# A change to a kernel

A Trainium2 kernel in Tile. Each change is traced through the code before it is run; then its result is given, and at the end why.

## The inputs

From the reference program:

~~~python
D_MODEL = 1024
BATCH = 1
SEQ = 512
DEPTH = 1
HEAD_DIM = D_MODEL // 16
NSA_HEADS = 6
NSA_KV_GROUPS = 2
NSA_HPG = NSA_HEADS // NSA_KV_GROUPS
CMP_BLOCK = 32
CMP_STRIDE = 16
CMP_HIDDEN = 2 * HEAD_DIM
SLC_BLOCK = 64
SLC_TOPN = 16
WINDOW = 512
NSA_QBLOCK = 64
FORCE_BONUS = 1000.0
NEG_BIG = -1e30
LB_FLOOR = 1e-30
SB_HEADS = 4
SB_QBLOCK = 128
HG_HEADS = 6
HG_KDIM = HEAD_DIM
HG_VDIM = HEAD_DIM
HG_CHUNK = 64
NUM_BUCKETS = 32
MAX_DISTANCE = 128
D_NSA = NSA_HEADS * HEAD_DIM
D_KV = NSA_KV_GROUPS * HEAD_DIM
D_SB = SB_HEADS * HEAD_DIM
D_HG = HG_HEADS * HG_VDIM
D_MIX = D_NSA + D_SB + D_HG
N_GATES = NSA_HEADS * 3
SPLIT_SIZES = (D_NSA, D_KV, D_KV, D_KV, D_KV, D_KV, D_KV, N_GATES, D_NSA,
               D_SB, D_SB, D_SB, D_SB,
               HG_HEADS * HG_KDIM, HG_HEADS * HG_KDIM, D_HG, D_HG)
D_IN = sum(SPLIT_SIZES)
ALPHA = (2 * DEPTH) ** 0.25
OUT_INIT_SCALE = (8 * DEPTH) ** -0.25
LN_EPS = 1e-5
RMS_EPS = 1e-6
_drawn_inputs = setup_inputs
def setup_inputs(seed: int = 0) -> dict:
    key = jax.random.key(seed)
    ks = jax.random.split(key, 13)
    def nrm(k, shape, scale):
        return jax.random.normal(k, shape, jnp.float32) * scale
    x = nrm(ks[0], (BATCH, SEQ, D_MODEL), 1.0)
    w_in = nrm(ks[1], (DEPTH, D_MODEL, D_IN), D_MODEL ** -0.5)
    cmp_pos = nrm(ks[2], (DEPTH, CMP_BLOCK, HEAD_DIM), 0.1)
    w_ck1 = nrm(ks[3], (DEPTH, CMP_BLOCK * HEAD_DIM, CMP_HIDDEN), (CMP_BLOCK * HEAD_DIM) ** -0.5)
    w_ck2 = nrm(ks[4], (DEPTH, CMP_HIDDEN, HEAD_DIM), CMP_HIDDEN ** -0.5)
    w_cv1 = nrm(ks[5], (DEPTH, CMP_BLOCK * HEAD_DIM, CMP_HIDDEN), (CMP_BLOCK * HEAD_DIM) ** -0.5)
    w_cv2 = nrm(ks[6], (DEPTH, CMP_HIDDEN, HEAD_DIM), CMP_HIDDEN ** -0.5)
    hg_lb = nrm(ks[7], (DEPTH, HG_HEADS * HG_KDIM), 0.5)
    hg_norm_w = 1.0 + nrm(ks[8], (DEPTH, D_HG), 0.05)
    w_out = nrm(ks[9], (DEPTH, D_MIX, D_MODEL), D_MIX ** -0.5 * OUT_INIT_SCALE)
    ln_g = 1.0 + nrm(ks[10], (DEPTH, D_MODEL), 0.05)
    ln_b = nrm(ks[11], (DEPTH, D_MODEL), 0.02)
    rel_bias = nrm(ks[12], (NUM_BUCKETS, NSA_HEADS), 0.5)
    return {'x': x, 'w_in': w_in, 'cmp_pos': cmp_pos, 'w_ck1': w_ck1, 'w_ck2': w_ck2,
            'w_cv1': w_cv1, 'w_cv2': w_cv2, 'hg_lb': hg_lb, 'hg_norm_w': hg_norm_w,
            'w_out': w_out, 'ln_g': ln_g, 'ln_b': ln_b, 'rel_bias': rel_bias}
def setup_inputs(seed=0):
    import zlib
    import numpy as np
    out = dict(_drawn_inputs(seed))
    spreads = {}
    factors = {'cmp_pos': 8.0,
     'w_ck1': 5.583,
     'w_ck2': 6.102,
     'hg_norm_w': 6.71,
     'ln_b': 2.835,
     'rel_bias': 4.85}
    for name, (base, spread) in spreads.items():
        noise = np.random.default_rng([zlib.crc32(name.encode()), seed]).standard_normal(out[name].shape)
        drawn = base * np.exp(spread * noise) if base else spread * noise
        out[name] = jnp.asarray(drawn.astype(out[name].dtype))
    for name, factor in factors.items():
        out[name] = (out[name] * factor).astype(out[name].dtype)
    return out
~~~

## The kernel

This version passes the check below. Parts that the changes do not touch are left out, as marked.

~~~python
import math
import types
import numpy as np
import concourse.bass as bass
import concourse.tile as tile
from concourse import bacc, mybir
from concourse.bass_utils import run_bass_kernel_spmd
F32 = mybir.dt.float32
F32R = mybir.dt.float32r
U8 = mybir.dt.uint8
AF = mybir.ActivationFunctionType
ALU = mybir.AluOpType
AX = mybir.AxisListType
PSUM = bass.MemoryType.PSUM
DRAM = bass.MemoryType.DRAM
P = 128
S = 512
DM = 1024
KT = DM // P
NT = S // P
HD = 64
NSA_H, SB_H, HG_H = 6, 4, 6
HPG = 3
NCMP = 31
BIG = 1e30
ALPHA = 2.0 ** 0.25
LN_EPS = 1e-5
RMS_EPS = 1e-6
LB_FLOOR = 1e-30
OFF = dict(q=0, kc=384, vc=512, ks=640, vs=768, kw=896, vw=1024, g=1152, nz=1170, sq=1554, sk=1810,
           sv=2066, sz=2322, hq=2578, hf=2962, hi=3346, hz=3730)
GROUPS = dict(
    hf0=((OFF["hf"], 256),),
    hf1=((OFF["hf"] + 256, 128), (OFF["hq"], 128)),
    hq=((OFF["hq"] + 128, 256),),
    hi=((OFF["hi"], 256),),
    hi_sv=((OFF["hi"] + 256, 128), (OFF["sv"], 128)),
    sq=((OFF["sq"], 256),),
    sk=((OFF["sk"], 256),),
    sv_vs=((OFF["sv"] + 128, 128), (OFF["vs"], 128)),
    q=((OFF["q"], 64), (OFF["q"] + 192, 64), (OFF["q"] + 64, 64), (OFF["q"] + 256, 64)),
    q_kc=((OFF["q"] + 128, 64), (OFF["q"] + 320, 192)),
    vc_ks=((OFF["vc"], 256),),
    kw_sz=((OFF["kw"], 128), (OFF["sz"], 128)),
    vw_g_hz=((OFF["vw"], 146), (OFF["hz"], 128)),
    hz=((OFF["hz"] + 128, 256),),
    sz_nz=((OFF["sz"] + 128, 128), (OFF["nz"], 128)),
    nz=((OFF["nz"] + 128, 256),),
)
ORDER = (
    "x Lhf1 hf1 Lhq 3*hf1 2*hq Lhi_sv 2*hq p1 Lhi 4*hi_sv p1 2*hi Lsq 2*hi const 2*p1 p0 3*p1 p0 sq p1 sq p0 2*sq p0 "
    "p1 sk p0 sk Lsk p0 sv_vs p0 sk p2 s1 p0 s1 s0 s1 sv_vs p2 Lsv_vs p2 sk 2*p2 s0 p2 s0 s2 2*s3 p2 sv_vs s3 s1 s3 "
    "sv_vs v3 s2 v3 p2 q Lq p0 v3 s2 s0 q 2*v1 Lq_kc q_kc v1 q s2 q v2 q_kc v2 Lvc_ks 2*q_kc 2*vc_ks v2 p2 v0 2*vc_ks "
    "Lkw_sz v0 ck kw_sz v0 2*kw_sz Lvw_g_hz ckf kw_sz cv 4*vw cvf c0 c1 3*n0 n1 2*n0 n2 3*n1 Lhz 2*w0 n2 3*hz 2*n2 "
    "3*n4 n2 n1 w0 n3 n4 w1 n3 hz n3 n4 sz_nz n5 w1 n3 w1 n3 w2 Lsz_nz 2*w2 2*n5 3*n6 w3 n6 w3 n6 2*n5 w3 3*w4 f1 w5 "
    "4*n7 w5 sz_nz w5 n7 n8 w6 n9 w6 2*n8 n10 w6 sz_nz n8 4*n9 n8 sz_nz n10 m4 w7 f0 n10 2*w7 f2 w8 n11 2*w8 w9 n11 "
    "2*w9 n11 n10 n11 m3 n11 nz n10 w10 Lnz 2*w10 w11 nz w11 nz 2*o0 nz w11 2*o0 4*o1 end "
)
BUFS = dict(at=3, g2=33, kkp=4, ma=2, mb=4, nb=2, p0=1, p5=4, psa=3, psc=1, raw=3, sa=8, sb=6, ta=8, tb=10, ti=1, w=16)
SPLITS = dict(ck=(0, 1), cv=(0, 1), hf1=(1, 1), hq=(1, 3))
FROM_DRAM = ('sq', 'sk', 'q', 'q_kc', 'o0', 'o2', 'o4', 'o6')
ENGINES = dict(q1='v', cl='p', e20='v', e21='p', hq='v', hs='v', hv0='v', hv2='a', k1='a', kb0='p', kb1='p', kb2='p', kd0='v',
    kt='v', mz0='v', mz1='v', mz2='p', mz3='p', mz4='v', nw0='v', qs0='p', qs1='v', qs2='p', tmpta='a', tmptb='v', z3='v')
POOL_TILES = (1, 3)
LN_VECTOR = ((0, 1), (2, 0), (2, 1))
WARM = 8
LEVELS = (64, 32, 16, 8, 4, 2, 1)
PLAIN = 32
GELU_C = math.sqrt(2.0 / math.pi)
def order():
    for t in ORDER.split():
        n, _, name = t.rpartition("*")
        yield from [name] * int(n or 1)
def bucket(rel):
    n = np.maximum(rel, 0)
    big = 16 + (np.log(np.maximum(n, 1) / 16.0) / math.log(8.0) * 16).astype(np.int64)
    return np.where(n < 16, n, np.clip(big, 0, 31))
def constants():
    c = {}
    c["ident"] = np.eye(P, dtype=np.float32)
    j = np.arange(1024)
    one = np.zeros((33, 2048), np.float32)
    for base, rel in ((0, j - 127), (1024, j - 527)):
        b = np.where(rel < 0, 32, bucket(rel))
        one[b, base + j] = 1.0
    c["onehot"] = one
    p = np.arange(P)[:, None]
    c["strict"] = np.where(p > p.T, 0.0, -BIG).astype(np.float32)
    c["rst"] = np.broadcast_to(np.where(np.arange(S) % P == 0, 0.0, 1.0), (P, S)).astype(np.float32)
    c["rowm"] = (np.arange(P) >= 31).astype(np.float32)[:, None]
    m = []
    s = np.arange(P)
    for L in LEVELS:
        t = np.array([b * 2 * L + L + l for b in range(P // (2 * L)) for l in range(L)])
        m.append(((s[:, None] // (2 * L)) == (t[None, :] // (2 * L)))
                 & ((s[:, None] % (2 * L) < L) | ((s[:, None] % (2 * L) == L) & (s[:, None] == t[None, :]))))
    c["hgmask"] = np.concatenate(m, 1).astype(np.float32)
    return c
def urgent(f):
    def g(self, *a):
        with self.tc.high_priority():
            return f(self, *a)
    return g
class Net:
    def __init__(self, tc, a, out):
        self.tc, self.nc, self.a, self.out = tc, tc.nc, a, out
        self.n = 0
    def nm(self, s):
        self.n += 1
        return f"{s}_{self.n}"
    def eng(self, key, default):
        return {"v": self.nc.vector, "p": self.nc.gpsimd}[ENGINES.get(key, default)]
    def copy(self, key, out, in_, default="a"):
        e = ENGINES.get(key, default)
        if e == "a":
            self.nc.scalar.copy(out, in_)
        else:
            self.eng(key, default).tensor_copy(out, in_)
    def room(self, pool, tag, cap, shape, dt, s):
        t = pool.tile([P, cap], dt, tag=tag, name=self.nm(s))
        t = t[:shape[0], :math.prod(shape[1:])]
        names = "abcd"[:len(shape) - 1]
        if len(names) > 1:
            t = t.rearrange(f"p ({' '.join(names)}) -> p {' '.join(names)}", **dict(zip(names, shape[1:])))
        return t
    def g2(self, shape=(P, S), dt=F32, s="g"):
        return self.room(self.g2p, "g2", S, shape, dt, s)
    def t2(self, shape=(P, S), dt=F32, s="t", tag="ta"):
        return self.room(self.tp[tag], tag, S, shape, dt, s)
    def p5(self, shape, dt=F32, s="p"):
        return self.room(self.p5p, "p5", 1536, shape, dt, s)
    def raw(self, shape, s="raw"):
        return self.room(self.rawp, "raw", 1024, shape, F32, s)
    def small(self, shape, dt=F32, s="s", tag="sa"):
        return self.sp[tag].tile(list(shape), dt, tag=tag, name=self.nm(s))
    def wslot(self, shape, dt, s="w"):
        return self.room(self.wp, "w", 1024, shape, dt, s)
    def ps_in(self):
        return self.psa.tile([P, S], F32, tag="in", name=self.nm("pi"))
    def ps(self, tag="ma"):
        return self.psm[tag].tile([P, S], F32, tag=tag, name=self.nm(tag))
    def ps_acc(self):
        return self.psc.tile([P, S], F32, tag="acc", name=self.nm("pc"))
    def split(self, hi, lo, src, scale=None):
        nc = self.nc
        if scale is None:
            nc.scalar.copy(hi, src)
            nc.vector.tensor_tensor(out=lo, in0=src, in1=hi.bitcast(F32), op=ALU.subtract)
        else:
            nc.scalar.activation(hi, src, AF.Copy, scale=scale)
            nc.vector.scalar_tensor_tensor(out=lo, in0=src, scalar=scale, in1=hi.bitcast(F32),
                                           op0=ALU.mult, op1=ALU.subtract)
    def zero(self, ap):
        self.nc.gpsimd.memset(ap, 0.0)
    def zero_r(self, ap, p0=0):
        n, w = ap.shape
        self.nc.gpsimd.tensor_copy(ap, self.zeros[p0:p0 + n].to_broadcast([n, w]))
    def claim(self, t):
        self.nc.gpsimd.memset(t[:, 0:1], 0.0)
        return t
    def load_consts(self):
        nc, a = self.nc, self.a
        cp = self.cp
        self.zeros = cp.tile([P, 1], F32, name="zeros")
        nc.gpsimd.memset(self.zeros, 0.0)
    def load_more_consts(self):
        nc, a, cp = self.nc, self.a, self.cp
        self.rst = self.g2(s="rst")
        nc.sync.dma_start(out=self.rst, in_=a["rst"])
        self.rowm = cp.tile([P, 1], F32, name="rowm")
        nc.sync.dma_start(out=self.rowm, in_=a["rowm"])
        self.eps_rms = cp.tile([P, 1], F32, name="eps_rms")
        nc.gpsimd.memset(self.eps_rms, RMS_EPS)
        self.eps_ln = cp.tile([P, 1], F32, name="eps_ln")
        nc.gpsimd.memset(self.eps_ln, LN_EPS)
    def load_x(self, first):
# ... lines 177 to 180 left out
        for c in range(4):
            ks = slice(2 * (c % 2), 2 * (c % 2) + 2)
            xt = self.p5([P, 2, S], s="xt")
            n = 1 if c == 0 else 2
            if c % 2 == 0:
                raw = self.raw([P, 4, 256])
                hi, lo = self.wslot([P, 4, 256], F32R, "hi"), self.wslot([P, 4, 256], F32R, "lo")
                grp.append((2 * c, hi, lo))
            for e in range(0, 2, n):
                nc.sync.dma_start(out=xt[:, e:e + n], in_=a["xt"][:, c * 2 + e:c * 2 + e + n])
                if e == 0:
                    nc.sync.dma_start(out=raw[:, ks], in_=first[:, 2 * c:2 * c + 2])
            with self.tc.high_priority():
                if c == 0:
                    for e in range(2):
                        nc.scalar.copy(self.xh[c][:, e], xt[:, e])
                    nc.vector.tensor_copy(hi[:, ks], raw[:, ks])
                    for e in range(2):
                        nc.vector.tensor_tensor(out=self.xl[c][:, e], in0=xt[:, e], in1=self.xh[c][:, e].bitcast(F32), op=ALU.subtract)
                    nc.vector.tensor_tensor(out=lo[:, ks], in0=raw[:, ks], in1=hi[:, ks].bitcast(F32), op=ALU.subtract)
                else:
                    self.split(self.xh[c], self.xl[c], xt)
                    self.split(hi[:, ks], lo[:, ks], raw[:, ks])
        return grp
    def warm(self):
        nc = self.nc
        z = self.t2((P, P), s="z")
        nc.vector.memset(z, 0.0)
        ps = self.ps("mb")
        for _ in range(WARM):
            nc.tensor.matmul(ps[:, 0:P], z[:, :P], z[:, :P], start=True, stop=True)
    def xpart(self, which, kt):
        return (self.xh if which == 0 else self.xl)[kt // 2][:, kt % 2, :]
    def load_part(self, src, quick=False, name=None, r=0):
        nc = self.nc
        raw = self.raw(src.shape)
        hi, lo = self.wslot(src.shape, F32R, "hi"), self.wslot(src.shape, F32R, "lo")
        nc.sync.dma_start(out=raw, in_=src)
        with self.tc.high_priority():
            m = SPLITS[name][r > 0] if name in SPLITS else 3
            if m == 3:
                nc.scalar.copy(hi, raw)
                nc.scalar.activation(lo, hi.bitcast(F32), AF.Copy, scale=-1.0)
                if name in FROM_DRAM:
                    nc.gpsimd.dma_start(out=lo, in_=src, accum_op=ALU.add)
                else:
                    nc.gpsimd.dma_start(out=lo.bitcast(F32), in_=raw, accum_op=ALU.add)
                return hi, lo
            if m == 2:
                nc.gpsimd.tensor_copy(hi, raw)
            else:
                nc.scalar.copy(hi, raw)
            eng = nc.vector if m else nc.gpsimd
            eng.tensor_tensor(out=lo, in0=raw, in1=hi.bitcast(F32), op=ALU.subtract)
        return hi, lo
    def load_group(self, src, quick=None, rows=None, name=None):
        k0, k1 = rows or (0, src.shape[1])
        n = 1024 // src.shape[2]
        return [(r, *self.load_part(src[:, r:min(r + n, k1)], quick is True or (quick is not None and r >= quick), name, r))
                for r in range(k0, k1, n)]
    def group(self, name):
        o, w = 0, 0
        for k, segs in GROUPS.items():
            o, w = o + w, 8 * sum(n for _, n in segs)
            if k == name:
                break
        return self.a["w_in"][:, o:o + w].rearrange("p (k c) -> p k c", k=KT)
    PASSES = ((0, 0), (0, 1), (1, 0))
    def steps(self, grp):
        return [(w[m][:, k, :], x, r + k) for r, *w in grp for m, x in self.PASSES for k in range(w[m].shape[1])]
    def feat(self, grp, cols, step):
        pss = [self.ps_in() for _ in cols]
        parts = [(r + k, *(t[:, k:k + step] for t in w)) for r, *w in grp for k in range(0, w[0].shape[1], step)]
        for n, part in enumerate(parts):
            for ps, c0 in zip(pss, cols):
                js = self.steps([part])
                for j, (w, x, kt) in enumerate(js):
                    self.nc.tensor.matmul(ps, w[:, c0:c0 + P], self.xpart(x, kt), start=(n == 0 and j == 0),
                                          stop=(n == len(parts) - 1 and j == len(js) - 1))
        return pss
    def blocks(self, grp, *fs):
        for b, f in enumerate(fs):
            ps = self.ps_in()
            for n, part in enumerate(grp):
                if b or n:
                    yield
                js = self.steps([part])
                for j, (w, x, kt) in enumerate(js):
                    self.nc.tensor.matmul(ps, w[:, b * P:(b + 1) * P], self.xpart(x, kt), start=(n == 0 and j == 0),
                                          stop=(n == len(grp) - 1 and j == len(js) - 1))
            f(ps)
    def tiles(self, grp, w, f):
        for i in range(NT):
            if i:
                yield
            f(i, self.tok(grp, w, i))
    def tok(self, grp, w_, i):
        ps = self.ps_in()
        js = self.steps(grp)
        for j, (w, x, kt) in enumerate(js):
            self.nc.tensor.matmul(ps[:, :w_], self.xpart(x, kt)[:, i * P:(i + 1) * P], w[:, :w_],
                                  start=(j == 0), stop=(j == len(js) - 1))
        return ps
    def qstack(self, ps, scale):
        nc = self.nc
        res = []
        for b, o in ((0, 64), (64, 0)):
            t = self.g2(dt=F32R, s="q")
            hi, lo, src = t[b:b + 64, :], t[o:o + 64, :], ps[b:b + 64, :]
            self.split(hi, lo, src, scale)
            res.append(t)
        return res
    def kstack(self, ps, dst=None):
        nc = self.nc
        res = []
        for n, (b, o) in enumerate(((0, 64), (64, 0))):
            th, tl = dst[n] if dst else (self.g2(dt=F32R, s="kh"), self.g2(dt=F32R, s="kl"))
            self.zero_r(tl[o:o + 64, :], o)
            src = ps[b:b + 64, :]
            nc.scalar.copy(th[b:b + 64, :], src)
            self.copy("kh", th[o:o + 64, :], src)
            nc.vector.tensor_tensor(out=tl[b:b + 64, :], in0=src, in1=th[b:b + 64, :].bitcast(F32), op=ALU.subtract)
            res.append((th, tl))
        return res
    def qk(self, out, q, i, k):
        lhs = q[:, i * P:(i + 1) * P]
        for e in range(2):
            self.nc.tensor.matmul(out, lhs, k[e], start=(e == 0), stop=(e == 1))
    def vsplit(self, src, dst):
        src = src.rearrange("p (h d) -> p h d", d=HD)
        self.split(dst[:, :, 0:HD], dst[:, :, HD:P], src)
    def pv(self, pts, vt, acc, first, last, pt_tag, ps_tag):
        nc = self.nc
        jobs = ((0,), (1,), (2, 3))
        for js in jobs:
            ps = self.ps(ps_tag)
            o = 0
            cols = []
            for j in js:
                cols.append((j, o))
                for i in range(j, NT):
                    nc.tensor.transpose(ps[:, o:o + P], pts[i][:, j * P:(j + 1) * P], self.ident)
                    o += P
            h, l = self.t2(dt=F32R, s="ph", tag=pt_tag), self.t2(dt=F32R, s="pl", tag=pt_tag)
            self.split(h[:, :o], l[:, :o], ps[:, :o])
            for t in (h, l):
                for j, b in cols:
                    w = S - j * P
                    nc.tensor.matmul(acc[:, j * P:], vt[j], t[:, b:b + w],
                                     start=(first and j == 0 and t is h), stop=(last and j == 3 and t is l))
            if j < 3:
                yield
    OFFS = (0, 128, 384, 768)
    def parts(self, t):
        return [t[:, o:o + P * (i + 1)] for i, o in enumerate(self.OFFS)]
    def fold(self, acc, u, half, tag):
        nc = self.nc
        tmp = self.t2(s="tmp", tag=tag)
        self.copy("tmp" + tag, tmp[0:64, :], acc[64:128, :])
        nc.vector.tensor_tensor(out=u[half * 64:half * 64 + 64, :], in0=acc[0:64, :], in1=tmp[0:64, :], op=ALU.add)
    def sigmoid(self, ps, t):
        nc = self.nc
        nc.scalar.activation(t, ps, AF.Abs)
        nc.scalar.activation(t, t, AF.Exp, scale=-1.0)
        nc.scalar.activation(t, t, AF.Ln, bias=1.0)
        nc.vector.scalar_tensor_tensor(out=t, in0=ps, scalar=0.0, in1=t, op0=ALU.min, op1=ALU.subtract)
        nc.scalar.activation(t, t, AF.Exp)
    @urgent
    def silu(self, ps, z):
        self.sigmoid(ps, z)
        self.nc.vector.tensor_tensor(out=z, in0=ps, in1=z, op=ALU.mult)
    @urgent
    def times_silu(self, us, ps):
        t = self.tp["ti"].tile([P, 2 * P], F32, tag="ti", name=self.nm("si"))[:, :P * len(us)]
        self.silu(ps, t)
        for p, u in enumerate(us):
            self.eng("ts", "p").tensor_tensor(out=u, in0=u, in1=t[:, p * P:(p + 1) * P], op=ALU.mult)
    def mixed(self, kt, u, z=None):
        nc = self.nc
        if z is not None:
            self.eng(f"mz{kt}", "p").tensor_tensor(out=u, in0=u, in1=z, op=ALU.mult)
        t = self.wslot([P, 2, S], F32R, "mx")
        self.split(t[:, 0, :], t[:, 1, :], u)
        self.mix[kt] = (t[:, 0, :], t[:, 1, :])
    def bias_tables(self):
        nc, a = self.nc, self.a
        one = self.p5((33, 1024), s="one")
        tb = self.small((33, 8), s="tb", tag="sb")
        nc.gpsimd.memset(tb, BIG)
        nc.sync.dma_start(out=tb[0:32, 0:6], in_=a["rel_bias"])
        th, tl = (self.small((33, 8), F32R, s="tb", tag="sb") for _ in range(2))
        nc.scalar.activation(tb[0:32, 0:6], tb[0:32, 0:6], AF.Copy, scale=-1.0)
        self.split(th, tl, tb)
        self.vec = self.drp.tile([6, 2048], F32, name="vec")
        for half, n in ((0, 640), (1, 1024)):
            if half:
                one = self.p5((33, 1024), s="one")
            cs = slice(half * 1024, half * 1024 + n)
            nc.sync.dma_start(out=one[:, :n], in_=a["onehot"][:, cs])
            onr = self.p5((33, 1024), F32R, s="one")
            nc.gpsimd.tensor_copy(onr[:, :n], one[:, :n])
            sb = self.p5((6, 1024), s="bv")
            for e in range(0, n, S):
                m = min(S, n - e)
                ps = self.ps("mb")
                for t in (th, tl):
                    nc.tensor.matmul(ps[0:6, :m], t[:, 0:6], onr[:, e:e + m], start=(t is th), stop=(t is tl))
                nc.scalar.copy(sb[:, e:e + m], ps[0:6, :m])
            nc.sync.dma_start(out=self.vec[:, cs], in_=sb[:, :n])
    def cmp_bias(self, g):
        t = self.t2((96, S), s="cb", tag="nb")
        for hp in range(HPG):
            src = self.vec[g * HPG + hp:g * HPG + hp + 1, 0:1]
            ap = bass.AP(tensor=src.tensor, offset=src.offset + 1024, ap=[[16, 32], [1, S]])
            self.nc.sync.dma_start(out=t[hp * 32:(hp + 1) * 32, :], in_=ap)
        return t
    def head_bias(self, h):
        t = self.t2(s="nb", tag="nb")
        src = self.vec[h:h + 1, 0:1]
        ap = bass.AP(tensor=src.tensor, offset=src.offset, ap=[[1, P], [1, S]])
        self.nc.sync.dma_start(out=t, in_=ap)
        return t
    @urgent
    def comp_rows(self, ps):
# ... lines 405 to 407 left out
        for o in range(2):
# ... lines 409 to 411 left out
            for g in range(2):
                for q in range(2):
                    b = slice(g * 64, g * 64 + 64)
                    pos = self.post[b, o * 16 + q:o * 16 + 16:2].unsqueeze(2).to_broadcast([64, 8, 32 - o])
                    nc.vector.tensor_tensor(out=t[q * 64:q * 64 + 64, :, g, 0:32 - o], in0=src[b, q, :, o:32], in1=pos, op=ALU.add)
            d = self.p5([P, 8, 2, 64], F32R, "cd")
            t = t.rearrange("p r g n -> p r (g n)")
            nc.scalar.copy(d[:, :, 0], t)
            self.eng("cl", "p").tensor_tensor(out=d[:, :, 1], in0=t, in1=d[:, :, 0].bitcast(F32), op=ALU.subtract)
            res.append(d.rearrange("p r e c -> p r (e c)"))
        return res
    def load_pos(self):
        nc, a = self.nc, self.a
        self.post = self.cp.tile([P, 32], F32, name="post")
        for g in range(2):
            nc.sync.dma_start(out=self.post[g * 64:g * 64 + 64], in_=a["cmp_pos"])
        self.twice = self.cp.tile([P, 64], F32, name="twice")
        nc.gpsimd.tensor_tensor(out=self.twice, in0=self.ident[:, 0:64], in1=self.ident[:, 64:128], op=ALU.add)
    def load_pairs(self, src, name):
        nc = self.nc
        res = []
        for r in range(0, src.shape[1], 8):
            raw = self.raw([P, 8, P])
            nc.sync.dma_start(out=raw, in_=src[:, r:r + 8])
            m = SPLITS.get(name, (0, 1))[r > 0]
            for e in range(0, 8, 4):
                w = self.wslot([P, 4, 2, P], F32R, "wc")
                with self.tc.high_priority():
                    if m == 2:
                        nc.gpsimd.tensor_copy(w[:, :, 0], raw[:, e:e + 4])
                    else:
                        nc.scalar.copy(w[:, :, 0], raw[:, e:e + 4])
                    eng = nc.vector if m else nc.gpsimd
                    eng.tensor_tensor(out=w[:, :, 1], in0=raw[:, e:e + 4], in1=w[:, :, 0].bitcast(F32), op=ALU.subtract)
                res.append(w.rearrange("p k e c -> p k (e c)"))
        return res
    def comp_hidden(self, ts, w1, name):
        nc = self.nc
        w = self.load_pairs(w1, name)
        ps = self.ps_in()
        for kt in range(16):
            nc.tensor.matmul(ps[:, 0:256], ts[kt // 8][:, kt % 8], w[kt // 4][:, kt % 4], start=(kt == 0), stop=(kt == 15))
        hs = self.t2((P, 256), s="hs")
        self.copy("hs", hs, ps[:, 0:256])
        ps = self.ps("mb")
        for e in range(2):
            nc.tensor.matmul(ps[:, 0:64], hs[:, e * P:(e + 1) * P], self.twice, start=(e == 0), stop=(e == 1))
        v = self.small((P, 64), s="hv", tag="sb")
        nc.scalar.copy(v, ps[:, 0:64])
        y = self.small((P, 64), s="hy", tag="sb")
        nc.vector.tensor_tensor(out=y, in0=v, in1=v, op=ALU.mult)
        nc.vector.tensor_scalar(out=y, in0=y, scalar1=0.044715, scalar2=1.0, op0=ALU.mult, op1=ALU.add)
# ... lines 464 to 468 left out
        nc.vector.tensor_scalar(out=y, in0=y, scalar1=-1.0, scalar2=1.0, op0=ALU.mult, op1=ALU.add)
        r = self.small((P, 2, 32), s="hr", tag="sb")
        nc.vector.tensor_tensor(out=r[:, :, ::-1], in0=y.rearrange("p (g n) -> p g n", g=2),
                                in1=v.rearrange("p (g n) -> p g n", g=2), op=ALU.mult)
        return r.rearrange("p g n -> p (g n)")
    def comp_k(self, y):
        nc, a = self.nc, self.a
        w2 = self.small((P, P), s="w2", tag="sb")
        for e in range(2):
            nc.sync.dma_start(out=w2[:, e * 64:(e + 1) * 64], in_=a["w_ck2"][0])
        ps = self.ps("mb")
        nc.tensor.matmul(ps[:, 0:64], w2, y, start=True, stop=True)
        self.kc = []
        for g, b in ((0, 0), (1, 64)):
            t = self.g2((P, 2, 160), F32R, "kc")
            self.zero_r(t.rearrange("p a n -> p (a n)"))
            src = ps[:, g * 32:(g + 1) * 32]
            hi = t[:, 0, 64:96]
            nc.scalar.copy(hi, src)
            nc.vector.tensor_tensor(out=t[b:b + 64, 1, 64:96], in0=src[b:b + 64], in1=hi[b:b + 64].bitcast(F32), op=ALU.subtract)
            self.kc.append(t)
    def comp_v(self, y):
        nc, a = self.nc, self.a
        w2 = self.small((P, 64), s="w2", tag="sb")
        nc.sync.dma_start(out=w2, in_=a["w_cv2"][0])
        self.vcz = []
        for g in range(2):
            y3 = self.small((P, 96), s="y3", tag="sb")
            nc.vector.tensor_copy(y3.rearrange("p (h n) -> p h n", h=3),
                                  y[:, g * 32:(g + 1) * 32].unsqueeze(1).to_broadcast([P, 3, 32]))
            ps = self.ps("mb")
            nc.tensor.matmul(ps[0:96, 0:64], y3, w2, start=True, stop=True)
            z = self.g2([96, 3, P], F32R, "vcz")
            self.zero_r(z.rearrange("p h d -> p (h d)"))
            for h in range(3):
# ... lines 504 to 506 left out
    def nsa_cmp(self, g):
# ... lines 508 to 510 left out
        for hp in range(HPG):
            for e in range(2):
                nc.tensor.matmul(ps[0:96, :], self.kc[g][:, e, 64 - 32 * hp:160 - 32 * hp], self.q[hp][g], start=(hp == 0 and e == 0),
                                 stop=(hp == 2 and e == 1))
        st = self.t2((96, S), s="st", tag="ta")
        nc.vector.tensor_tensor(out=st, in0=ps[0:96, :], in1=cb, op=ALU.add)
        ps = self.ps()
        for i in range(NT):
            nc.tensor.transpose(ps[:, i * 96:(i + 1) * 96], st[:, i * P:(i + 1) * P], self.ident[0:96, 0:96])
        sv = ps[:, 0:384].rearrange("p (x n) -> p x n", n=32)
        mn = self.small((P, 12), s="mn", tag="sb")
        nc.vector.tensor_reduce(out=mn, in_=sv, axis=AX.X, op=ALU.min)
        pc = self.t2((P, 12, 32), s="pc", tag="ta")
        nc.vector.tensor_tensor(out=pc, in0=sv, in1=mn.unsqueeze(2).to_broadcast([P, 12, 32]), op=ALU.subtract)
        nc.scalar.activation(pc, pc, AF.Exp, scale=-1.0)
        sm = self.small((P, 12), s="sm", tag="sb")
        nc.vector.tensor_reduce(out=sm, in_=pc, axis=AX.X, op=ALU.add)
        nc.vector.reciprocal(sm, sm)
# ... lines 529 to 533 left out
        for i in range(NT):
            nc.tensor.transpose(ps[0:96, i * P:(i + 1) * P], pc[:, 3 * i:3 * i + 3, :].rearrange("p h n -> p (h n)"), self.ident)
        h, l = self.g2((96, S), F32R, "ch"), self.g2((96, S), F32R, "cl")
        self.split(h, l, ps[0:96, :])
        return h, l
    def nsa_exp(self, h, src, dst, mn, sm):
        nc = self.nc
        n = dst.shape[1]
        nc.vector.tensor_tensor_reduce(out=dst, in0=src, in1=self.nb[h][:, n - 1::-1], scale=1.0, scalar=3e38,
                                       op0=ALU.add, op1=ALU.min, accum_out=mn)
        nc.scalar.activation(dst, dst, AF.Exp, bias=mn, scale=-1.0, accum_out=sm)
    def nsa_probs(self, h, branch):
        nc = self.nc
        g, hp = divmod(h, HPG)
        q = self.q[hp][g]
        pts = self.parts(self.p5((P, 1280), s="pt"))
        stats = lambda: [self.small((P, 4), s=n, tag="sb") for n in ("mn", "sm")]
        if branch == 0:
            other = self.small((P, P), s="p0", tag="p0")
            ps = self.ps()
            self.qk(ps[:, 0:2 * P], q, 0, [t[:, :, 0:P] for t in self.kk[g]])
            mn, sm = stats()
            self.p0[h] = other, *stats()
            for b, (p, m, e) in enumerate(((pts[0], mn, sm), self.p0[h])):
                self.nsa_exp(h, ps[:, b * P:(b + 1) * P], p, m[:, 0:1], e[:, 0:1])
        else:
            pts[0], mn, sm = self.p0.pop(h)
        yield
        for i in range(1, NT):
# ... lines 563 to 573 left out
    def sb_head(self, h):
        nc = self.nc
        q, k = self.sq[h], self.sk[h]
        a = self.parts(self.p5((P, 1280), s="sz"))
        for i in range(NT):
            n = P * (i + 1)
            z = a[i]
            ps = self.ps("mb")
            self.qk(ps[:, :n], q, i, [t[:, :n] for t in k])
            if i:
                self.copy(f"z{i}", z[:, :n - P], ps[:, :n - P])
            nc.vector.tensor_tensor(out=z[:, n - P:], in0=ps[:, n - P:n], in1=self.strict, op=ALU.add)
            l, r = self.t2(s="sl", tag="tb")[:, :n], self.t2(s="sr", tag="tb")[:, :n]
            nc.scalar.activation(l, z, AF.Abs)
            nc.scalar.activation(l, l, AF.Exp, scale=-1.0)
# ... lines 589 to 593 left out
            if i < NT - 1:
                yield
        self.sb[h] = a
    def hg_lower(self):
        nc, a = self.nc, self.a
        m = self.cp.tile([P, 3], F32, name="hlb")
        nc.sync.dma_start(out=m, in_=a["hg_lb"])
        e = self.cp.tile([P, 3], F32, name="hle")
        nc.vector.tensor_tensor(out=e, in0=m, in1=m, op=ALU.subtract)
        nc.scalar.activation(e, e, AF.Exp)
        d = self.cp.tile([P, 3], F32, name="hld")
        nc.vector.reciprocal(d, e)
        nc.vector.tensor_tensor(out=e, in0=e, in1=d, op=ALU.mult)
        lb = self.cp.tile([P, 3], F32, name="hl0")
        nc.vector.tensor_tensor(out=lb, in0=e, in1=e, op=ALU.subtract)
        self.l1 = self.cp.tile([P, 3], F32, name="l1")
        nc.scalar.activation(self.l1, lb, AF.Ln, bias=1.0, scale=-1.0)
        self.l0 = self.cp.tile([P, 3], F32, name="l0")
# ... lines 612 to 614 left out
        self.nl0 = self.cp.tile([P, 3], F32, name="nl0")
        nc.vector.tensor_scalar(out=self.nl0, in0=self.l0, scalar1=-1.0, scalar2=None, op0=ALU.mult)
    def hg_gate(self, ps, p):
# ... lines 618 to 626 left out
        key0 = self.cp.tile([P, NT], F32, name=f"key0{p}")
# ... lines 628 to 631 left out
        nc.vector.scalar_tensor_tensor(out=bb, in0=bb, scalar=self.l0[:, p:p + 1], in1=L, op0=ALU.max, op1=ALU.add)
        b = self.g2(s="b")
        nc.vector.tensor_tensor_scan(b, self.rst, bb, 0.0, ALU.mult, ALU.add)
        nk = self.claim(self.g2(s="nk"))
        self.eng(f"kb{p}", "p").tensor_tensor(out=nk, in0=ab, in1=b, op=ALU.add)
        return key0, b, nk
    def hg_buffers(self):
        nc, a, cp = self.nc, self.a, self.cp
        self.ident = cp.tile([P, P], F32, name="ident")
        nc.sync.dma_start(out=self.ident, in_=a["ident"])
        self.hgmask = cp.tile([P, 448], U8, name="hgmask")
        t = self.t2((P, 448), s="hm")
        nc.sync.dma_start(out=t, in_=a["hgmask"])
        nc.gpsimd.tensor_copy(self.hgmask, t)
        self.nw = self.g2((P, 384), s="nw")
        nc.sync.dma_start(out=self.nw, in_=a["hg_norm_w"][0:1, :].broadcast_to([P, 384]))
        self.qz = [self.g2([P, NT, 2, 64], s="qz") for i in range(3)]
        self.kn = 0
        self.ones = cp.tile([P, 1], F32, name="ones")
        nc.gpsimd.memset(self.ones, 1.0)
        self.z0 = [cp.tile([P, NT, 2], F32, name=f"z0{i}") for i in range(3)]
        self.st = [self.g2([P, 3, P], s="st") for _ in range(3)]
        self.kz = [self.g2(s="kz") for i in range(3)]
        for t in self.qz + self.z0 + self.kz + self.st:
            self.zero(t)
    def hg_pair(self, p, q, key0, b, nk, o):
        nc = self.nc
        att = self.room(self.atp, "at", 1024, (P, NT, 2, P), F32, "att")
        self.zero(att.rearrange("p c h t -> p (c h t)"))
        heads = [(h, slice(h * 64, h * 64 + 64)) for h in range(2)]
        for h, r in heads:
            self.eng("z0", "p").tensor_tensor(out=self.z0[p][r, :, h], in0=key0[r], in1=q[r, ::P], op=ALU.mult)
        for li in (6, *range(6)):
            L = LEVELS[li]
            nb = S // (2 * L)
            bv, kv = (t.rearrange("p (n l) -> p n l", l=2 * L) for t in (b, nk))
            e = self.t2(s="e").rearrange("p (n l) -> p n l", l=2 * L)
            kk, qz = self.kz[self.kn % len(self.kz)], self.qz[self.kn % len(self.qz)]
            self.kn += 1
            kw = kk.rearrange("p (n l) -> p n l", l=2 * L)[:, :, 0:L + 1]
            nc.vector.tensor_tensor(out=kw, in0=kv[:, :, 0:L + 1], in1=bv[:, :, L:L + 1].to_broadcast([P, nb, L + 1]),
                                    op=ALU.subtract)
            nc.scalar.activation(kw, kw, AF.Exp, scale=-1.0)
            qv = q.rearrange("p (c n k l) -> p c n k l", c=NT, k=2, l=L)
            if L > 1:
                ev = e[:, :, L:2 * L]
                nc.vector.tensor_tensor(out=ev, in0=bv[:, :, L:2 * L], in1=bv[:, :, L:L + 1].to_broadcast([P, nb, L]),
                                        op=ALU.subtract)
                nc.scalar.activation(ev, ev, AF.Exp)
                evc = e.rearrange("p (c n) l -> p c n l", c=NT)
            for h, r in heads:
# ... lines 683 to 685 left out
                else:
                    self.copy("q1", qo, qv[r, :, :, 1, :])
            ps = self.ps()
            for c in range(NT):
                nc.tensor.matmul(ps[:, c * P:(c + 1) * P], kk[:, c * P:(c + 1) * P],
                                 qz[:, c, :, :].rearrange("p h t -> p (h t)"), start=True, stop=True)
            m = self.hgmask[:, li * 64:(li + 1) * 64].rearrange("p (n l) -> p n l", l=L)
            if L >= PLAIN:
# ... lines 694 to 711 left out
        for c in range(3):
            nc.tensor.transpose(ps[:, c * P:(c + 1) * P], kd[:, c, :], self.ident)
        nc.tensor.matmul(ps[0:1, 384:392], self.ones, self.z0[p].rearrange("p c h -> p (c h)"), start=True, stop=True)
        nc.scalar.copy(att[0:1, :, :, 0], ps[0:1, 384:392].rearrange("p (c h) -> p c h", c=NT))
        kt = self.t2((P, 3, P), s="kt")
        self.copy("kt", kt, ps[:, 0:384].rearrange("p (c t) -> p c t", c=3))
        st = self.st[p]
        ps = self.ps()
        for c in range(3):
            nc.tensor.matmul(ps[:, c * P:(c + 1) * P], kt[:, c, :], self.hv[p][:, c, :], start=True, stop=True)
        for c in range(3):
            for h in range(2):
# ... lines 724 to 732 left out
        for c in range(NT):
            if c:
                nc.tensor.matmul(po[:, c * P:(c + 1) * P], qs[:, c * P:(c + 1) * P], st[:, c - 1, :], start=True, stop=False)
            for h in range(2):
                nc.tensor.matmul(po[:, c * P + h * 64:c * P + h * 64 + 64], att[:, c, h, :],
                                 self.hv[p][:, c, h * 64:h * 64 + 64], start=(c == 0), stop=(c == 0 or h == 1))
        sq = self.t2(s="sq")
        nc.scalar.activation(sq, po, AF.Square)
        ms = self.small((P, 8), s="ms")
        nc.vector.tensor_reduce(out=ms, in_=sq.rearrange("p (g e) -> p g e", g=8), axis=AX.X, op=ALU.add)
        nc.scalar.activation(ms, ms, AF.Ln, bias=self.eps_rms, scale=1.0 / 64)
        nc.scalar.activation(ms, ms, AF.Exp, scale=-0.5)
# ... lines 745 to 749 left out
    def hg_finish(self, p, o):
        nc = self.nc
        ps = self.ps_in()
        for i in range(NT):
            nc.tensor.transpose(ps[:, i * P:(i + 1) * P], o[:, i * P:(i + 1) * P], self.ident)
        self.mixed(5 + p, ps)
    def out_weights(self, kts, n, half):
        return self.load_part(self.a["w_out"][:, half, kts:kts + n], name=f"o{kts}", r=half)
    def out_part(self, i, half, pairs, singles, parts=1):
        nc = self.nc
        first = (i, half) not in self.y
        if first:
            self.y[i, half] = self.g2(s="y")
            nc.sync.dma_start(out=self.y[i, half], in_=self.a["x"][0, i * P:(i + 1) * P, half * S:(half + 1) * S])
        rows = [(kt + e, w2[0][:, e, :], w2[1][:, e, :]) for kt, w2 in pairs.items() for e in range(2)]
        rows += [(kt, w1[0][:, 0, :], w1[1][:, 0, :]) for kt, w1 in (singles or {}).items()]
        tok = slice(i * P, (i + 1) * P)
        jobs = [(m[:, tok], w) for kt, wh, wl in rows for m, w in zip((*self.mix[kt], self.mix[kt][0]), (wh, wh, wl))]
        for p in range(parts):
            n = S // parts
            cs = slice(p * n, (p + 1) * n)
            y, ps = self.y[i, half][:, cs], self.ps_in()[:, :n]
            for j, (m, w) in enumerate(jobs):
                nc.tensor.matmul(ps, m, w[:, cs], start=(j == 0), stop=(j == len(jobs) - 1))
            nc.vector.scalar_tensor_tensor(out=y, in0=y, scalar=ALPHA if first else 1.0, in1=ps, op0=ALU.mult, op1=ALU.add)
    def norm_stats(self, i):
# ... lines 776 to 805 left out
    def body(self, ctx):
        tc, nc, a = self.tc, self.nc, self.a
        def pool(name, **k):
            n = BUFS.get(name, 1)
            if n:
                k["bufs"] = n
            return ctx.enter_context(tc.tile_pool(name=name, **k))
        self.cp = pool("const")
        self.sp = {t: pool(t) for t in ("sa", "sb", "p0")}
        self.wp = pool("w")
        self.rawp = pool("raw")
        self.g2p = pool("g2")
        self.atp = pool("at")
        self.tp = {t: pool(t) for t in ("ta", "tb", "nb", "ti")}
        self.p5p = pool("p5")
        self.kkp = pool("kkp")
        self.drp = pool("dr", space=DRAM)
        self.psa = pool("psa", space=PSUM)
        self.psm = {t: pool(t, space=PSUM) for t in ("ma", "mb")}
        self.psc = pool("psc", space=PSUM)
        self.mix, self.y = {}, {}
        nc.scalar.preload_act_table_set("natural_log_exp_and_others")
        self.load_consts()
        self.warm()
        self.loaded, self.probs, self.kb, self.hq = {}, {}, [], []
        self.zt, self.sb, self.pcs, self.nb, self.p0, self.kk = {}, {}, {}, {}, {}, None
        going = {}
        for step in order():
# ... lines 834 to 846 left out
    def load(self, name, **k):
        if name not in self.loaded:
            self.loaded[name] = self.load_group(self.group(name), name=name, **k)
        return self.loaded[name]
    def do_x(self):
        g = self.load_x(self.group("hf0"))
        self.load_more_consts()
        self.hg_lower()
        pss = self.feat(g, (0, P), 2)
        self.kb = [self.hg_gate(pss[0], 0), self.hg_gate(pss[1], 1)]
    def add_hq(self, ps):
        self.hq.append(self.g2(s="hq"))
        self.copy("hq", self.hq[-1], ps)
    def do_hf1(self):
        return self.blocks(self.load("hf1", quick=True), lambda ps: self.kb.append(self.hg_gate(ps, 2)), self.add_hq)
    def do_hq(self):
        self.hg_buffers()
        self.hv = [self.g2((P, NT, P), s="hv") for _ in range(3)]
        self.ho = [self.claim(self.g2(s="ho")) for _ in range(3)]
        return self.blocks(self.load("hq"), self.add_hq, self.add_hq)
    def do_hi(self):
        def f(i, ps):
            for p in range(2):
                self.copy(f"hv{p}", self.hv[p][:, i, :], ps[:, p * P:(p + 1) * P])
        return self.tiles(self.load("hi"), 256, f)
    def do_hi_sv(self):
        self.sv = [self.g2((P, 4, P), F32R, "sv") for _ in range(NT)]
        def f(i, ps):
            self.copy("hv2", self.hv[2][:, i, :], ps[:, 0:P])
            self.vsplit(ps[:, P:2 * P], self.sv[i][:, 0:2])
        return self.tiles(self.load("hi_sv"), 256, f)
    def do_const(self):
        self.strict = self.cp.tile([P, P], F32, name="strict")
        self.nc.sync.dma_start(out=self.strict, in_=self.a["strict"])
        self.bias_tables()
        self.load_pos()
    def do_p(self, p):
        return self.hg_pair(p, self.hq[p], *self.kb[p], o=self.ho[p])
    def do_sq(self):
        self.sq = []
        f = lambda ps: self.sq.extend(self.qstack(ps, 0.125))
        return self.blocks(self.load("sq"), f, f)
    def do_sk(self):
        self.sk = []
        f = lambda ps: self.sk.extend(self.kstack(ps))
        return self.blocks(self.load("sk"), f, f)
    def do_sv_vs(self):
        self.vn = {0: [self.g2((P, 2, 2, P), F32R, "vs") for _ in range(2)]}
        self.su = [self.claim(self.g2(s="su")) for _ in range(2)]
        def f(i, ps):
            self.vsplit(ps[:, 0:P], self.sv[i][:, 2:4])
            self.vsplit(ps[:, P:2 * P], self.vn[0][i // 2][:, i % 2])
        return self.tiles(self.load("sv_vs"), 256, f)
    def do_s(self, h):
        return self.sb_head(h)
    def do_v(self, h):
        acc = self.ps_acc()
        yield from self.pv(self.sb.pop(h), [self.sv[j][:, h, :] for j in range(NT)], acc, True, True, "tb", "mb")
        self.fold(acc, self.su[h // 2], h % 2, "tb")
    def do_q(self):
        self.q = []
        f = lambda ps: self.q.append(self.qstack(ps, -0.125))
        return self.blocks(self.load("q"), f, f)
    def do_q_kc(self):
        return self.blocks(self.load("q_kc"), lambda ps: self.q.append(self.qstack(ps, -0.125)),
                           lambda ps: setattr(self, "cd_k", self.comp_rows(ps)))
    def keys(self, branch, ps):
        if not self.kk:
            self.kk = [[self.room(self.kkp, "kk", 1024, (P, 2, S), F32R, "kk") for _ in range(2)] for _ in range(2)]
        self.kstack(ps, [[t[:, branch] for t in ts] for ts in self.kk])
    def do_vc_ks(self):
        return self.blocks(self.load("vc_ks"), lambda ps: setattr(self, "cd_v", self.comp_rows(ps)),
                           lambda ps: self.keys(0, ps))
    def do_ck(self):
        self.hid_k = self.comp_hidden(self.cd_k, self.a["w_ck1"], "ck")
    def do_ckf(self):
        self.comp_k(self.hid_k)
    def do_cv(self):
        self.hid_v = self.comp_hidden(self.cd_v, self.a["w_cv1"], "cv")
    def do_cvf(self):
        self.comp_v(self.hid_v)
    def do_kw_sz(self):
        return self.blocks(self.load("kw_sz", quick=4), lambda ps: self.keys(1, ps), self.gate("s0"))
    def gate(self, name):
        def f(ps):
            self.zt[name] = self.g2(s="zz")
            self.silu(ps, self.zt[name])
        return f
    def do_vw(self):
        nc = self.nc
        self.gates = self.cp.tile([P, NT, 18], F32, name="gates")
        self.vn[1] = [self.g2((P, 2, 2, P), F32R, "vw") for _ in range(2)]
        def f(i, ps):
            self.vsplit(ps[:, 0:P], self.vn[1][i // 2][:, i % 2])
            gt = self.gates[:, i, :]
            nc.scalar.activation(gt, ps[:, 128:146], AF.Exp, scale=-1.0)
            nc.vector.tensor_scalar(out=gt, in0=gt, scalar1=1.0, scalar2=None, op0=ALU.add)
            nc.vector.reciprocal(gt, gt)
            if i == 0:
                g0v = gt.rearrange("p (h b) -> p h b", b=3)[:, :, 0]
                nc.vector.tensor_scalar(out=g0v, in0=g0v, scalar1=self.rowm, scalar2=None, op0=ALU.mult)
            self.times_silu([self.ho[0][:, i * P:(i + 1) * P]], ps[:, 146:274])
        return self.tiles(self.load("vw_g_hz", quick=6), 274, f)
    def do_c(self, grp):
        if not self.pcs:
            self.us = [self.claim(self.g2(s="u")) for _ in range(3)]
        self.pcs[grp] = self.nsa_cmp(grp)
    def do_n(self, n):
        h, branch = divmod(n, 2)
        if branch == 0:
            self.nb[h] = self.head_bias(h)
        return self.nsa_probs(h, branch)
    def do_w(self, n):
        h, branch = divmod(n, 2)
        grp, hp = divmod(h, HPG)
        if branch == 0:
            self.acc = self.ps_acc()
            for e in range(2):
                self.nc.tensor.matmul(self.acc, self.vcz[grp][:, hp, :], self.pcs[grp][e], start=(e == 0), stop=False)
        pts, vt = self.probs.pop((h, branch))
        yield from self.pv(pts, vt, self.acc, False, branch == 1, "ta", "mb")
        if branch == 1:
            self.fold(self.acc, self.us[h // 2], h % 2, "ta")
    def do_hz(self):
        def f(i, ps):
            self.times_silu([self.ho[p][:, i * P:(i + 1) * P] for p in (1, 2)], ps[:, 0:256])
        return self.tiles(self.load("hz"), 256, f)
    def do_sz_nz(self):
        return self.blocks(self.load("sz_nz"), self.gate("s1"), self.gate(0))
    def do_nz(self):
        return self.blocks(self.load("nz"), self.gate(1), self.gate(2))
    def do_f(self, p):
        self.hg_finish(p, self.ho[p])
    def do_m(self, kt):
        if kt < 3:
            self.mixed(kt, self.us[kt], self.zt[kt])
        else:
            self.mixed(kt, self.su[kt - 3], self.zt[f"s{kt - 3}"])
    def do_o(self, half):
        ws = {kt: self.out_weights(kt, 2, half) for kt in (6, 4)}
        mid = {3: self.out_weights(3, 1, half)}
        for i in range(NT):
            if i:
                yield
            self.out_part(i, half, ws, mid)
# ... lines 992 to 1001 left out
        for kt in range(3):
# ... lines 1003 to 1011 left out
def build(tc, a, out):
    from contextlib import ExitStack
    with ExitStack() as ctx:
        Net(tc, a, out).body(ctx)
def layout(inputs):
    r = {k: np.asarray(inputs[k]) for k in ("x", "w_ck2", "w_cv2", "hg_norm_w", "ln_g", "ln_b", "rel_bias")}
    tiles = lambda m: m.reshape(-1, P, m.shape[-1]).transpose(1, 0, 2)
# ... lines 1019 to 1029 left out
def kernel(**inputs):
    nc = bacc.Bacc("TRN2", target_bir_lowering=False, num_devices=1)
    arrays = layout(inputs)
    a = {k: nc.dram_tensor(k, v.shape, mybir.dt.from_np(v.dtype), kind="ExternalInput").ap() for k, v in arrays.items()}
    out = nc.dram_tensor("out", (1, S, DM), F32, kind="ExternalOutput").ap()
    with tile.TileContext(nc, auto_bufs=True) as tc:
        build(tc, a, out)
    r = run_bass_kernel_spmd(nc, [arrays], core_ids=[0])
    return r.results[0]["out"]
~~~

## The check

Each version is built for the chip and then run in the instruction-level simulator with its race detector on. The run must end, and the outputs must be finite and agree with the reference within bounds. A version can fail by a data race, a semaphore race, a deadlock, NaN or inf, wrong values, a read of memory that it has not written, or a refusal by the build. The simulator fills memory that was never written with NaN and refuses most reads of bytes that still belong to an earlier tile. Tile gives a tile its slot at its first write; tiles of one tag take their slots in the order in which the code first writes them, while other ready work may be reordered; a deadlock over slots is found when the kernel is built.

## Change 1, to the kernel above

~~~diff
--- before.py
+++ after.py
@@ -304,8 +304,9 @@
         return res
     def qk(self, out, q, i, k):
         lhs = q[:, i * P:(i + 1) * P]
-        for e in range(2):
-            self.nc.tensor.matmul(out, lhs, k[e], start=(e == 0), stop=(e == 1))
+        self.nc.tensor.matmul(out, lhs, k[0], start=True, stop=False)
+        self.nc.tensor.matmul(out, lhs[64:128], k[1][64:128], start=False, stop=False)
+        self.nc.tensor.matmul(out, lhs[0:64], k[1][0:64], start=False, stop=True)
     def vsplit(self, src, dst):
         src = src.rearrange("p (h d) -> p h d", d=HD)
         self.split(dst[:, :, 0:HD], dst[:, :, HD:P], src)
~~~

### Trace

1. The diff has one hunk, in `qk`.
   - The loop of two K=128 matmuls becomes three matmuls into the same `out`.
   - The first is `lhs` by `k[0]`, with start and no stop.
   - The second is `lhs[64:128]` by `k[1][64:128]`, and the third is `lhs[0:64]` by `k[1][0:64]`, which carries the stop.
   - The PSUM tiles touched are those of the callers: tag `mb` in `sb_head` and tag `ma` in `nsa_probs`. No semaphore, pool tag or allocation is edited.

2. Question: is the sum still the same? `qstack` makes `t` with the high part in `t[b:b + 64, :]` and the low part in `t[o:o + 64, :]`, with (b,o) = (0,64) then (64,0). `kstack` puts the high part in both halves of `th`, the low part in `tl[b:b + 64, :]`, and zeros in the other half through `self.zero_r(tl[o:o + 64, :], o)`. The old second matmul contracted all 128 rows of `tl`. The new pair contracts rows 64 to 127 and then rows 0 to 63, which together are the same 128 products. For b=0 the second call multiplies the zero half and the third carries the correction; for b=64 the roles swap. Values agree up to the order of addition.

3. Question: are the bytes written? Both halves of `tl` are written, by `zero_r` and by the subtract into `tl[b:b + 64, :]`, and both halves of `q` by `split`. No unwritten read arises.

4. Shapes. In `sb_head`, `k` is `[t[:, :n] for t in k]`, with n = 128 at i=0, 256 at i=1 and 512 at i=3. `lhs` is [128,128], so each half is [64,128] and `out` is [128,n], at most 2048 bytes, one bank. In the `nsa_probs` branch 0 call, `t[:, :, 0:P]` is [128,2,128], its half is [64,2,128], and `ps[:, 0:2 * P]` has 256 columns. Operands of both matmuls start at partitions 64 and 0 alike, which are legal row-tile positions on the Trainium skill's tensor engine page. The dtype is F32R on both sides. The rest of the `nsa_probs` calls is left out.

5. Accumulation flags. The first matmul covers all of `out` with `first_mm`, so the bits of those columns are set on all four quadrants. The later two find the bits set and add. The flags close correctly as start, middle, stop, provided the writes take effect one after another.

6. Question: do they? The second matmul starts at partition 64 with K=64, so it sits in the row tile at row 64; the third sits in the row tile at row 0. Each has 128 output columns and writes partitions 0 to 127 of the same bank, so all four quadrants coincide. Their row groups are disjoint, and the tensor engine page describes matmuls on distinct row groups as running concurrently, with starts about 4 ns apart.

7. The Trainium skill's PSUM page says that different row tiles may not access one PSUM bank at the same time, that software must synchronise them, and that such a pair measured on the chip raises a collision at 4 or more fp32 columns. Here the pair shares 128 to 512 columns.

8. Question: does something order the pair? Both are on TensorE, issued back to back with no other instruction between them. Tile gives these two TensorE instructions on one bank only queue order, which suffices except across row tiles. No semaphore wait is placed between them, and the code adds none. In-order start and end of matmuls does not separate their overlapping streams of writes. The suspicion stands.

9. First against second: the K=128 matmul occupies every row group, including rows 64 to 127, so the second conflicts with it on the array; this pair is not the disjoint one. The following caller read, `nc.vector.tensor_tensor(out=z[:, n - P:], in0=ps[:, n - P:n]...)`, is a cross-engine dependency that Tile tracks.

10. First trip: `sb_head` at i=0 runs `self.qk(ps[:, :n], q, i, ...)` with n=128. The middle trip i=2 has 384 columns and the last has 512. Every call repeats the pair, so the exposure does not depend on data or on a rare schedule.

11. Other printed matmuls stay on one row tile: `pv` and `hg_pair` contract 128 rows, and `bias_tables` contracts 33 rows from partition 0. The disjoint-row-tile pair in one bank is new with this change.

12. Weighing: arithmetic, flags, initialisation and shapes hold. The fault is two unordered TensorE writes from row tiles 64 and 0 to one bank, met first at the first `sb_head` step. The forecast is a PSUM bank conflict reported as a data race; a build refusal of the row-tiled F32R form is a lesser possibility.

Verdict before the run: it fails with a data race (chance of passing: 12 in 100).

### Result

The version failed with a data race.

~~~text
PsumBankConflict: PSUM bank conflict (core 0): PE WRITE(mb_190_1216) and the earlier PE WRITE(mb_190_1216) both use PSUM bank 2, partitions 0-31, and nothing orders them: the earlier instruction is PE instruction #540 and engine PE is only synchronized with PE instructions through #518. PSUM collision: two Tensor Engine matmuls from different row tiles (stationary operands at SBUF partitions 64 and 0, tiling mode 64x128) write the same PSUM bank quadrant (partitions 0-127 and 0-127) without ordering. The PE array runs different row tiles of one tiling mode concurrently; on trn2 this is NRT error 1004 (PSUM_COLLISION) at 4 or more fp32 columns per matmul and silently wrong sums at 1-2 columns.
Prior Instruction I-1218 :  PE Matmult out=[dt.float32@mb_190_1216_set:[[512, 128], [1, 128]]] in=[dt.float32r@kl_169_1107_set+32768:[[512, 64], [1, 128]], dt.float32r@q_146_967_set+32768:[[512, 64], [1, 128]]] start_tensor_calc=False stop_tensor_calc=False tile_size=(64, 128) tile_position=(64, 0)  update:S[PE_49]+=2
Current Instruction I-1219 :  PE Matmult wait:S[Pool_49]>=44 out=[dt.float32@mb_190_1216_set:[[512, 128], [1, 128]]] in=[dt.float32r@kl_169_1107_set:[[512, 64], [1, 128]], dt.float32r@q_146_967_set:[[512, 64], [1, 128]]] start_tensor_calc=False stop_tensor_calc=True tile_size=(64, 128) tile_position=(0, 0)  update:S[PE_49]++1
~~~

## Trying a fix

Step 8 found this: I-1218 at `tile_position=(64, 0)` and I-1219 at `(0, 0)` write bank 2 unordered. By step 2 one half of `k[1]` is zero, so keeping only the half that `qstack` calls `b` leaves one row tile per product.

~~~diff
--- before.py
+++ after.py
@@ -106,4 +106,5 @@
         self.tc, self.nc, self.a, self.out = tc, tc.nc, a, out
         self.n = 0
+        self.qrow = {}
     def nm(self, s):
         self.n += 1
@@ -289,4 +290,5 @@
             hi, lo, src = t[b:b + 64, :], t[o:o + 64, :], ps[b:b + 64, :]
             self.split(hi, lo, src, scale)
+            self.qrow[id(t)] = b
             res.append(t)
         return res
@@ -306,6 +308,6 @@
         lhs = q[:, i * P:(i + 1) * P]
         self.nc.tensor.matmul(out, lhs, k[0], start=True, stop=False)
-        self.nc.tensor.matmul(out, lhs[64:128], k[1][64:128], start=False, stop=False)
-        self.nc.tensor.matmul(out, lhs[0:64], k[1][0:64], start=False, stop=True)
+        b = self.qrow[id(q)]
+        self.nc.tensor.matmul(out, lhs[b:b + 64], k[1][b:b + 64], start=False, stop=True)
     def vsplit(self, src, dst):
         src = src.rearrange("p (h d) -> p h d", d=HD)
~~~

Each product now has one K=128 matmul and one K=64 matmul, and only zero products are dropped. `sq[h]` pairs with `sk[h]`, and `self.q[hp][g]` with `kk[g]`, so `b` agrees. The message named no conflict between the K=128 matmul and I-1218. The remaining risks are a left-out `qk` call, likely with the same `q` object, and reuse of a bank by the other row tile, which should be ordered through its reader. Chance of passing: 86 in 100.

The patched version passed the check.

The run confirms that the build accepts the patch, that values agree, and that the detector reports nothing; left-out `qk` calls ran too, on which the forecast guessed. It was not run on a chip. The patch cures the fault: one half-height matmul per product remains. It gives up the other, a product with zeros, so the zeros from `zero_r` in `kstack` are no longer read by any printed line.

## Why change 1 failed

The deciding rule is in the Trainium skill's PSUM page: different row tiles may not write one bank quadrant at the same time, and software must order them. Queue order, all that Tile gives two TensorE writes to one tile with no other instruction between them, does not do so. Before the change, `qk` contracted all 128 rows in both of its matmuls, so no two row tiles met in `out`. The fault is real on trn2: error 1004 is measured there at 4 or more columns per matmul.

The trace in hindsight. Steps 6 to 8 decided it, and their conclusions hold. Step 9 is right that the K=128 matmul is not in the reported pair; the patched version keeps it in front of a half-height one and passed. Step 12's lesser possibility, a build refusal of the row-tiled F32R form, is settled: the program was built and reached the checker. Step 8 is too broad in one sentence, "No semaphore wait is placed between them": the later matmul carries a wait on a Pool semaphore. That wait does not order the two PE writes, so the step's conclusion stands.

To carry over. When two matmuls use different row tiles of one tiling mode, as when one is split along the contraction rows, check whether both write one PSUM bank quadrant, at the same columns or not: distinct row tiles of one tiling mode may run concurrently, and queue order does not separate their writes.
